# A change to a kernel

A Trainium2 kernel in raw Bass. Each change is traced through the code before it is run; then its result is given, and at the end why.

## The inputs

From the reference program:

~~~python
D_MODEL = 1024
BATCH = 1
SEQ = 512
DEPTH = 2
N_A_LAYERS = DEPTH // 2
N_B_LAYERS = DEPTH - N_A_LAYERS
EPS = 1e-6
CHUNK = 128
A_WIDTH = 2 * D_MODEL
A_GROUP_WIDTH = 256
A_GROUPS = A_WIDTH // A_GROUP_WIDTH
HEAD_DIM = 128
DILATED_GROUPS = ((128, 1), (512, 4), (2048, 16))
N_GROUPS = len(DILATED_GROUPS)
Q_HEADS_PER_GROUP = D_MODEL // HEAD_DIM
KV_HEADS_PER_GROUP = 2
Q_PER_KV = Q_HEADS_PER_GROUP // KV_HEADS_PER_GROUP
N_Q_HEADS = N_GROUPS * Q_HEADS_PER_GROUP
N_KV_HEADS = N_GROUPS * KV_HEADS_PER_GROUP
B_WIDTH = Q_HEADS_PER_GROUP * HEAD_DIM
BAND = 128
DEPTH_2 = 1
HEAD_DIM_2 = 64
FOX_HEADS = 8
DIFF_HEADS = 4
FOX_WIDTH = FOX_HEADS * HEAD_DIM_2
DIFF_WIDTH = DIFF_HEADS * 2 * HEAD_DIM_2
MIX_WIDTH = FOX_WIDTH + DIFF_WIDTH
IN_WIDTH = 3 * FOX_WIDTH + FOX_HEADS + 3 * DIFF_WIDTH
D_FF = ((8 * D_MODEL // 3 + 255) // 256) * 256
BLOCK_Q = 128
_drawn_inputs = setup_inputs
def setup_inputs(seed=0):
    out = dict(first_inputs(seed))
    for name, value in second_inputs(seed + 1).items():
        if name != "x":
            out[name + "_2"] = value
    return out
def setup_inputs(seed=0):
    import zlib
    import numpy as np
    out = dict(_drawn_inputs(seed))
    spreads = {}
    factors = {'a_ada_b': 8.0,
     'a_norm_g': 4.894,
     'a_sgu_g': 8.0,
     'a_b_spatial': 8.0,
     'kv_ada_b': 8.0,
     'kv_norm_g': 8.0,
     'k_norm_g': 8.0,
     'b_ada_b': 8.0,
     'b_norm_g': 8.0,
     'b_q_norm_g': 8.0,
     'ln1_g_2': 42.424,
     'ln2_g_2': 42.761,
     'b_f_2': 192.487,
     'fox_qk_g_2': 59.235,
     'diff_qk_g_2': 64.0,
     'diff_lam_2': 3.196,
     'diff_norm_g_2': 200.0}
    for name, (base, spread) in spreads.items():
        noise = np.random.default_rng([zlib.crc32(name.encode()), seed]).standard_normal(out[name].shape)
        drawn = base * np.exp(spread * noise) if base else spread * noise
        out[name] = __import__('jax').numpy.asarray(drawn.astype(out[name].dtype))
    for name, factor in factors.items():
        out[name] = (out[name] * factor).astype(out[name].dtype)
    return out
~~~

## The kernel

This version passes the check below. Parts that the changes do not touch are left out, as marked.

~~~python
import math
import numpy as np
import concourse.bass as bass
from concourse import mybir
from concourse.alu_op_type import AluOpType as ALU
F32 = mybir.dt.float32
F32R = mybir.dt.float32r
ACT = mybir.ActivationFunctionType
AX = mybir.AxisListType.X
P = 128
TOK = 512
TB = TOK // P
# ... lines 13 to 23 left out
FF1, FF2 = 16, 6
# ... lines 25 to 37 left out
W_DN2 = W_GU2 + FF2
W_END = W_DN2 + 4
# ... lines 40 to 78 left out
def program(nc, d):
# ... lines 80 to 90 left out
    KB = 1024
# ... lines 92 to 95 left out
    w_raw = [at(f"w_raw{s}", [P, 2048], take(8 * KB)) for s in range(2)]
# ... lines 97 to 109 left out
    w_hi = [at(f"w_hi{s}", [P, 2048], off_whi[s], F32R) for s in range(2)]
    w_lo = [at(f"w_lo{s}", [P, 2048], off_wlo[s], F32R) for s in range(2)]
# ... lines 112 to 228 left out
    def sem(name):
        return nc.alloc_semaphore(name)
# ... lines 231 to 233 left out
    w_loaded = [sem("w_loaded0"), sem("w_loaded1")]
# ... lines 235 to 242 left out
    hi_done, lo_done, lo_half_done = sem("hi_done"), sem("lo_done"), sem("lo_half_done")
    mm_done, acc_freed, v_gelu_done = sem("mm_done"), sem("acc_freed"), sem("v_gelu_done")
    gains_ready, ws_ready = sem("gains_ready"), sem("ws_ready")
    lam_part, lam_exp, lam_ready = sem("lam_part"), sem("lam_exp"), sem("lam_ready")
    sq_ready, sq_added, qsq_ready = sem("sq_ready"), sem("sq_added"), sem("qsq_ready")
    qlo_ready, half_zeroed, half_ready = sem("qlo_ready"), sem("half_zeroed"), sem("half_ready")
    sum_done, ln_done, y0_done, half_done = sem("sum_done"), sem("ln_done"), sem("y0_done"), sem("half_done")
    newton_done, rstd_done = sem("newton_done"), sem("rstd_done")
    gs_done, hx_done, hhi_done, hlo_done = sem("gs_done"), sem("hx_done"), sem("hhi_done"), sem("hlo_done")
    hx_start = sem("hx_start")
    xghi_done, xglo_done, shift_ready = sem("xghi_done"), sem("xglo_done"), sem("shift_ready")
    bias_done, bias_ready, pre_normed = sem("bias_done"), sem("bias_ready"), sem("pre_normed")
    v_sums_done, v_stat_dve, v_stat_act = sem("v_sums_done"), sem("v_stat_dve"), sem("v_stat_act")
    v_staged, mix_done, mix_freed = sem("v_staged"), sem("mix_done"), sem("mix_freed")
    gelu_done, tanh_done, uz_done = sem("gelu_done"), sem("tanh_done"), sem("uz_done")
    y_done, yhi_done, ylo_done = sem("y_done"), sem("yhi_done"), sem("ylo_done")
    qk_done, s_freed, max_done, exp_done = sem("qk_done"), sem("s_freed"), sem("max_done"), sem("exp_done")
    apart_done, spread_done, joint_step, far_ready, far_exp = sem("apart_done"), sem("spread_done"), sem("joint_step"), sem("far_ready"), sem("far_exp")
    p_ready, turn_done, v_placed = sem("p_ready"), sem("turn_done"), sem("v_placed")
    pt_act, pv_done = sem("pt_act"), sem("pv_done")
    z_exp, z_freed, z_part = sem("z_exp"), sem("z_freed"), sem("z_part")
    head_out, ybhi_done, yblo_done = sem("head_out"), sem("ybhi_done"), sem("yblo_done")
    wf_zeroed, wfhi_done, wflo_done, fg_done = sem("wf_zeroed"), sem("wfhi_done"), sem("wflo_done"), sem("fg_done")
    fgate_act, fgate_dve, c_masked_done, dist_scaled = sem("fgate_act"), sem("fgate_dve"), sem("c_masked_done"), sem("dist_scaled")
    cum_stored, c_row_loaded = sem("cum_stored"), sem("c_row_loaded")
# ... lines 268 to 273 stand in the diff
    def norm2(t, mi):
        return N_2 + 4 * t + max(0, t - 1) + mi
    def norm_d(a):
        return N_2 + (8, 13, 18, 19)[a]
    UNITS2 = [(kind, qb) for qb in range(TB) for kind in (2, 0, 1)]
    def ge(eng, semaphore, value):
        if not isinstance(value, int) or value > 0:
            eng.wait_ge(semaphore, value)
    V_CHUNKS = (*range(2, 8), *range(W_KV + 1, W_B, 2), *(W_Q2 + 3 * t + 2 for t in range(4)))
    def weights_at(u, par):
        if isinstance(u, int) and 2 * u + par in V_CHUNKS:
            return wv_hi[par], wv_lo[par]
        return w_hi[par], w_lo[par]
    def next_chunk(u, par):
        return (u, 1) if par == 0 else (u + 1, 0)
    def dilated(tile):
        return tile.rearrange("p (i r) -> p r i", r=4)
    def four(tile):
        return tile.rearrange("p (r i) -> p r i", r=4)
    def natural(tile, b):
        return four(tile)[:, :, 32 * b:32 * b + 32]
    TURNS = [[(0, P), (1, 0), (1, P), (2, 0)], [(2, P), (3, 0), (3, P)]]
    TURNS += [[(c, lo) for c in pair for lo in (2 * P, 3 * P)] for pair in ((0, 1), (2, 3))]
    def s_reads(u):
        before = sum(2 if kind == 2 else 1 for kind, qb in UNITS2[:u])
        return before, before % 2
    block = nc.Block()
    with block:
        @block.sync
        def _(sp):
            weights, ada_weights = d["weights"], d["ada"]
            def load(u, par, used=2048):
                src = weights[bass.ds(2 * u + par, 1), :, 0:used].rearrange("a p n -> p (a n)")
                sp.lower_ap_dma(src)
                ge(sp, lo_done, 2 * u + par - 3)
                sp.dma_start(w_raw[par][:, 0:used], src).then_inc(w_loaded[par], 16)
            def ada_row(k):
                src = ada_weights[bass.ds(k, 1), :, :].rearrange("a p n -> p (a n)")
                sp.lower_ap_dma(src)
                return src
            def ada_v_loads(u, par):
                for e in range(UNITS_V):
                    k = 2 * UNITS_V * u + UNITS_V * par + e
                    src = ada_row(k)
                    if isinstance(u, int) and k < UNITS_V:
                        sp.wait_ge(up_done, 12)
                    else:
                        sp.wait_ge(ada_done, k - 3)
                    sp.dma_start(ada_v[e][:, :], src).then_inc(ada_v_loaded[e], 16)
            def ada_loads(u, par):
                for e in range(UNITS_UZ):
                    k = 2 * UNITS_UZ * u + UNITS_UZ * par + e + FIRST_UZ_UNIT
                    src = ada_row(k)
                    if not (isinstance(u, int) and k < FIRST_UZ_UNIT + 2):
                        sp.wait_ge(ada_done, k - 1)
                    sp.dma_start(ada_raw[e][:, :], src).then_inc(ada_loaded[e], 16)
            def ada_out_loads(u, par):
                for e in range(UNITS_OUT):
                    k = 2 * UNITS_OUT * u + UNITS_OUT * par + e + FIRST_OUT_UNIT
                    src = ada_row(k)
                    if isinstance(u, int) and par == 0:
                        sp.wait_ge(ada_done, FIRST_OUT_UNIT - 1 + min(e, 1))
                        if e == 2:
                            sp.wait_ge(mix_done, AT)
                    else:
                        sp.wait_ge(ada_done, k - 3)
                    sp.dma_start(ada_out[e][:, :], src).then_inc(ada_out_loaded[e], 16)
            def ada_up_load(kt):
                if kt >= UP:
                    sp.wait_ge(up_done, 2 * (kt - UP) + 2)
                sp.dma_start(ada_up[kt % UP][:, :, :].rearrange("p e k -> p (e k)"), d["ada_first"][kt]).then_inc(ada_up_loaded[kt % UP], 16)
            sp.dma_start(c_in[:, :], d["c"]).then_inc(c_loaded, 16)
            for half in range(2):
                sp.dma_start(x[:, 4 * half:4 * half + 4, :], d["x"][:, 4 * half:4 * half + 4, :]).then_inc(x_loaded[half], 16)
            sp.dma_start(vecs[:, :], d["vecs"]).then_inc(vecs_loaded, 16)
            def first_load(half):
                for par in range(2):
                    part = slice(1024 * half, 1024 * half + 1024)
                    sp.dma_start(w_first[par][:, 4 * half:4 * half + 4, :].rearrange("p k n -> p (k n)"), weights[par][:, part])\
# ... lines 353 to 360 left out
            for par in range(2):
                load(1, par)
            ada_v_loads(0, 0)
            sp.dma_start(csil[1][:, :], d["c_2"][0].partition_broadcast(P)).then_inc(c2_loaded, 16)
            sp.dma_start(consts[:, :], d["tiles"]).then_inc(consts_loaded, 16)
            sp.dma_start(ws_t[:, :, :], d["spatial"]).then_inc(ws_loaded, 16)
            sp.dma_start(lam_rows[:, :], d["diff_lam_2"][0].rearrange("a b -> (a b)").partition_broadcast(P)).then_inc(small_loaded, 16)
            sp.dma_start(bf_col[:, :], d["b_f_2"].rearrange("a h -> h a")).then_inc(small_loaded, 16)
            sp.dma_start(wf_raw[:, :, :], d["forget"]).then_inc(small_loaded, 16)
            sp.dma_start(b_sp[:, :, :], d["a_b_spatial"][0].rearrange("g t -> (g t)").partition_broadcast(P)
                         .rearrange("p (g t) -> p g t", g=GROUPS)).then_inc(small_loaded, 16)
            load(2, 0)
            ada_v_loads(0, 1)
            load(2, 1)
            ada_v_loads(1, 0)
            ada_v_loads(1, 1)
            with sp.Fori(3, W_UZ // 2 + 1) as u:
                for par in range(2):
                    load(u, par)
                    ada_v_loads(u - 1, par)
            for par in range(2):
                load(W_UZ // 2 + 1, par)
                ada_loads(0, par)
            with sp.Fori(W_UZ // 2 + 2, W_OUTA // 2 + 1) as u:
                for par in range(2):
                    load(u, par)
                    ada_loads(u - W_UZ // 2 - 1, par)
            for par in range(2):
                load(W_OUTA // 2 + 1, par)
                ada_out_loads(0, par)
            with sp.Fori(W_OUTA // 2 + 2, W_KV // 2 + 1) as u:
                for par in range(2):
                    load(u, par)
                    ada_out_loads(u - W_OUTA // 2 - 1, par)
            for w in range(W_KV + 2, W_KV + 6):
                load(*divmod(w, 2))
            sp.wait_ge(acc_freed, 2 * W_KV - 12)
            for r in range(4):
                for b in range(4):
                    sp.dma_start(v_b[32 * r:32 * r + 32, b, 0:256], v_turn[32 * b:32 * b + 32, r, :]).then_inc(v_placed, 16)
            with sp.Fori(W_KV // 2 + 3, W_Q2 // 2) as u:
                for par in range(2):
                    load(u, par)
            with sp.Fori(W_Q2 // 2, W_DN2 // 2) as u:
# ... lines 405 to 410 stand in the diff
                sp.dma_start(d["out"][:, m, :], x[:, m, :]).then_inc(stored, 16)
            sp.wait_ge(stored, 16 * KT)
        @block.gpsimd
        def _(pool):
            def stage(j, par):
                ge(pool, mix_done, j - 1)
                nc.gpsimd.tensor_tensor(v_stage[par][:, :, :], v[:, :, bass.ds(j * P, P)],
                                        v_stat[:, 5, :].unsqueeze(2).broadcast_to([P, TB, P]), ALU.mult).then_inc(v_staged, 1)
            def sum_squares(k, total, tile):
                for m in range(1, KT - 1):
                    pool.wait_ge(sq_ready, 8 * k + m + 1)
                    if m > 1:
                        pool.wait_ge(sq_added, 6 * k + m - 1)
                    nc.gpsimd.tensor_tensor(total, tile(0) if m == 1 else total, tile(m), ALU.add).then_inc(sq_added, 1)
            nc.gpsimd.memset(one_row[:, :], 1.0).then_inc(one_ready, 1)
            nc.gpsimd.memset(idle[:, :].bitcast(F32), 0.0).then_inc(idle_ready, 1)
            nc.gpsimd.memset(half_r[:, :].bitcast(F32), 0.0).then_inc(half_zeroed, 1)
            nc.gpsimd.memset(eps_tile[:, :], EPS)
            nc.gpsimd.memset(ones_r[:, :].bitcast(F32), 1.0).then_inc(ones_ready, 1)
            pool.wait_ge(half_zeroed, 1)
            pool.wait_ge(ones_ready, 1)
            for e in range(2):
                if e:
                    pool.wait_ge(half_ready, 1)
                part = slice(64 * e, 64 * e + 64)
                nc.gpsimd.memset(half_r[part, part].bitcast(F32), 1.0).then_inc(half_ready, 1)
            pool.wait_ge(half_ready, 2)
            pool.wait_ge(v_stat_dve, 3)
            stage(0, 0)
            stage(1, 1)
            with pool.Fori(1, AT // 2) as i:
                for par in range(2):
                    stage(2 * i + par, par)
            sum_squares(1, sq_sum[:, :], lambda m: sq_a[m % 2][:, :])
            def quarters(m):
                pool.wait_ge(exp_done, 4 * m + 4)
                ge(pool, spread_done, m)
                stats = row_stat[:, 0, :, :].rearrange("p k n -> p (k n)").unsqueeze(1).broadcast_to([P, 4, 16])
                nc.gpsimd.tensor_tensor(row_apart[:, :, :], stats, own_quarter.unsqueeze(2).broadcast_to([P, 4, 16]), ALU.mult).then_inc(apart_done, 1)
            pool.wait_ge(blocks_loaded, 16)
            for m in range(QH):
                quarters(m)
            pool.wait_ge(pv_done, 4 * QH)
            nc.gpsimd.memset(wf_hi[:, :, :].bitcast(F32), 0.0).then_inc(wf_zeroed, 1)
# ... lines 455 to 460 stand in the diff
            def to_hi(u, par, used=2048):
                act.wait_ge(w_loaded[par], 16 * u)
                if not (isinstance(u, int) and 2 * u + par == 2):
                    act.wait_ge(mm_done, 4 * u + 2 * par - 2)
                nc.scalar.activation(weights_at(u, par)[0][:, 0:used], w_raw[par][:, 0:used], ACT.Copy).then_inc(hi_done, 1)
            def rstd_start(k, total, count, whole=False):
                act.wait_ge(sum_done, k + 1)
                ge(act, rstd_done if whole else newton_done, k)
                nc.scalar.activation(y0[:, :], total, ACT.Ln, scale=1.0 / count, bias=eps_col).then_inc(ln_done, 1)
                act.wait_ge(ln_done, k + 1)
                nc.scalar.activation(y0[:, :], y0[:, :], ACT.Exp, scale=-0.5).then_inc(y0_done, 1)
                act.wait_ge(y0_done, k + 1)
                if not whole:
                    act.wait_ge(rstd_done, k)
                nc.scalar.activation(y0_half[:, :], y0[:, :], ACT.Square, scale=math.sqrt(0.5 / count)).then_inc(half_done, 1)
            def square(src, hi, full, bias=0.0):
                nc.scalar.activation(hi[:, :], src[:, :], ACT.Square, bias=bias)
                nc.scalar.activation(full[:, :], src[:, :], ACT.Square, bias=bias).then_inc(qsq_ready, 1)
            def h_round(e, shift, dilate, kts=range(KT), h=h_hi):
                for kt in kts:
                    act.wait_ge(hx_done, 8 * e + kt + 1)
                    src, dst = hx[kt % 2][:, :], h[:, kt, :]
                    nc.scalar.activation(four(dst) if dilate else dst, dilated(src) if dilate else src, ACT.Identity,
                                         bias=mods[:, shift + kt:shift + kt + 1]).then_inc(hhi_done, 1)
            def x_round(i, m, dilate=False):
                act.wait_ge(gs_done, (1, 3, 4)[i])
                if dilate:
                    nc.scalar.activation(four(h_hi[:, m, :]), dilated(x[:, m, :]), ACT.Identity, scale=gscale[:, m:m + 1]).then_inc(xghi_done, 1)
                else:
                    nc.scalar.activation(xg_hi[:, m, :], x[:, m, :], ACT.Identity, scale=gscale[:, m:m + 1]).then_inc(xghi_done, 1)
# ... lines 491 to 503 left out
            for kt in range(KT):
                if kt == KT - 1:
                    to_hi(1, 0)
# ... lines 507 to 509 left out
                nc.scalar.activation(h_full[:, kt, :], x_n[:, kt, :], ACT.Identity, bias=shift, scale=gain).then_inc(hx_done, 1)
                act.wait_ge(hx_done, kt + 1)
                nc.scalar.activation(h_hi[:, kt, :], h_full[:, kt, :], ACT.Copy).then_inc(hhi_done, 1)
# ... lines 513 to 531 left out
            to_hi(1, 1)
# ... lines 533 to 535 left out
            to_hi(2, 0)
            v_chunk(1, 0)
            v_chunk(1, 1)
            for u in range(2, W_UZ // 2):
                for par in range(2):
                    to_hi(*next_chunk(u, par))
# ... lines 542 to 544 left out
            nc.scalar.activation(v_stat[:, 1, :], v_stat[:, 0, :], ACT.Ln, scale=1.0 / AW, bias=eps_col).then_inc(v_stat_act, 1)
            act.wait_ge(v_stat_act, 1)
            nc.scalar.activation(v_stat[:, 2, :], v_stat[:, 1, :], ACT.Exp, scale=-0.5).then_inc(v_stat_act, 1)
            act.wait_ge(v_stat_act, 2)
            nc.scalar.activation(v_stat[:, 3, :], v_stat[:, 2, :], ACT.Square, scale=math.sqrt(0.5 / AW)).then_inc(v_stat_act, 1)
            act.wait_ge(lam_part, 2)
            nc.scalar.activation(lam_two[:, :], lam_two[:, :], ACT.Exp).then_inc(lam_exp, 1)
            def uz_pair(u):
                j = 2 * u - W_UZ
                for par in range(2):
                    to_hi(*next_chunk(u, par))
# ... lines 556 to 560 left out
                    nc.scalar.activation(tanh_z[:, :], G[2 * par + 1][:, :], ACT.Tanh, scale=0.5).then_inc(tanh_done, 1)
                    act.wait_ge(y_done, j + par + 1)
                    nc.scalar.activation(y_hi[:, j + par, :], mixed[par][:, :], ACT.Copy).then_inc(yhi_done, 1)
# ... lines 564 to 569 left out
            for m in range(KT):
                to_hi(*divmod(W_OUTA + m + 1, 2))
                if m == KT - 1:
                    to_hi(W_KV // 2, 1)
# ... lines 574 to 577 left out
            to_hi(W_KV // 2 + 1, 0)
# ... lines 579 to 582 left out
            to_hi(W_KV // 2 + 1, 1)
            rstd_start(N_K, NB[:, :], P, True)
            rstd_start(N_K + 1, NB[:, :], P)
            for c in range(1, NKV // 2):
                u = W_KV // 2 + c
                for par in range(2):
                    tiles = (4 * c + 2 * par - 4, 4 * c + 2 * par - 3)
                    if (c, par) != (1, 0):
                        to_hi(*next_chunk(u, par))
# ... lines 592 to 602 left out
            def head(n, p, mho, attend, project):
# ... lines 604 to 607 left out
                def z_start():
                    act.wait_ge(mm_done, 2 * w0)
                    act.wait_ge(acc_freed, 2 * w0 - 17)
                    nc.scalar.activation(z_t[:, :], G[1][:, :], ACT.Exp, scale=-1.0).then_inc(z_exp, 1)
                    if not (isinstance(n, int) and n < 3):
                        act.wait_ge(head_out, n - 2)
                    nc.scalar.activation(z_b[1 - p][:, :], G[1][:, :], ACT.Copy).then_inc(z_freed, 1)
# ... lines 615 to 624 left out
                def turn_copy(m, c):
# ... lines 626 to 628 left out
                    nc.scalar.activation(p_t[c % 2][:, 0:width], (T0, T1)[c % 2][:, 0:width], ACT.Copy).then_inc(pt_act, 1)
# ... lines 630 to 640 left out
                if project:
                    to_hi(u0, 1)
                else:
                    to_hi(*divmod(W_OUTB + 1, 2))
# ... lines 645 to 654 left out
                if project:
                    squares(1)
                    rstd_start(k + 1, NB[:, :], P)
                    to_hi(u0 + 1, 0)
# ... lines 659 to 664 left out
            def out_round(n, p, mho):
                act.wait_ge(head_out, n - 1)
                nc.scalar.activation(yb_hi[:, mho + 4 * p, :], yb[:, :], ACT.Copy).then_inc(ybhi_done, 1)
# ... lines 668 to 676 left out
            for c in range(4):
                if c < 3:
                    to_hi(*divmod(W_OUTB + c + 2, 2))
                else:
                    act.wait_ge(wf_zeroed, 2)
                    act.wait_ge(small_loaded, 64)
                    nc.scalar.activation(wf_hi[:, :, 0:8], wf_raw[:, :, :], ACT.Copy).then_inc(wfhi_done, 1)
                for m in (2 * c, 2 * c + 1):
                    if m == KT - 1:
                        to_hi(*divmod(W_Q2 + 1, 2))
# ... lines 687 to 701 left out
            nc.scalar.activation(gate_exp[:, :], gate_abs[:, :], ACT.Exp, scale=-1.0).then_inc(fgate_act, 1)
            to_hi(*divmod(W_Q2 + 2, 2))
# ... lines 704 to 709 left out
            def turn2_copy(n):
                act.wait_ge(turn2_done, n + 1)
                width = (UNITS2[n % 12][1] + 1) * P
                nc.scalar.activation(pt_2[n % 3][:, 0:width], T0[:, 0:width], ACT.Copy).then_inc(pt2_done, 1)
            def fox_round(a):
                act.wait_ge(pv2_done, 12 * a + 12)
                nc.scalar.activation(m_hi[:, a, :], AD[:, :], ACT.Copy).then_inc(mhi_done, 1)
# ... lines 717 to 721 left out
            def diff_round(a):
                act.wait_ge(rstd_done, norm_d(a) + 1)
                nc.scalar.activation(m_hi[:, 4 + a, :], d_out[:, :], ACT.Copy).then_inc(mhi_done, 1)
# ... lines 725 to 734 left out
            to_hi(*divmod(W_Q2 + 3, 2))
# ... lines 736 to 738 left out
            for t in range(1, 5):
# ... lines 740 to 742 left out
                for u in range(12):
# ... lines 744 to 746 left out
                    if project and u == 8:
                        to_hi(*divmod(w0 + 3, 2))
# ... lines 749 to 752 left out
                    for e in range(sets):
                        ex = nc.scalar.activation(s_2[n % 3][:, e, 0:width], s_2[n % 3][:, e, 0:width], ACT.Exp, scale=-1.0,
# ... lines 755 to 762 left out
                    if t == 4 and u == 5:
                        to_hi(*divmod(W_OUT2 + 1, 2))
                    if project and u == 1:
                        to_hi(*divmod(w0 + 1, 2))
# ... lines 767 to 775 left out
                    if project and u == 4:
                        to_hi(*divmod(w0 + 2, 2))
# ... lines 778 to 783 left out
            for c in range(4):
                if c < 3:
                    to_hi(*divmod(W_OUT2 + c + 2, 2))
                for m in (2 * c, 2 * c + 1):
                    if m == KT - 1:
                        to_hi(W_GU1 // 2, 1)
# ... lines 790 to 793 left out
            to_hi(W_GU1 // 2 + 1, 0)
            def gate_up(u, f, par, first):
                shifted = isinstance(u, int) and par == 0
                if shifted:
                    act.wait_ge(pre_normed, 4)
                    nc.scalar.activation(tanh_g[0][:, :], pre[0][:, :], ACT.Tanh).then_inc(tanhg_done, 1)
                else:
                    if not isinstance(u, int):
                        to_hi(*next_chunk(u, par))
                    act.wait_ge(mm_done, 4 * u + 2 * par + 1)
                    ge(act, gulo_done, f + first - 1)
                    nc.scalar.activation(tanh_g[par][:, :], G[2 * par][:, :], ACT.Tanh, scale=0.5).then_inc(tanhg_done, 1)
                if shifted:
                    act.wait_ge(pre_normed, 6)
                else:
                    act.wait_ge(acc_freed, 4 * u + 2 * par - 14)
                nc.scalar.activation(gu_hi[:, f, :], gu[par][:, :], ACT.Copy).then_inc(guhi_done, 1)
            for par in range(2):
                gate_up(W_GU1 // 2, par, par, 0)
            with act.Fori(W_GU1 // 2 + 1, W_DN1 // 2) as u:
                for par in range(2):
                    gate_up(u, 2 * (u - W_GU1 // 2) + par, par, 0)
            with act.Fori(W_DN1 // 2, W_GU2 // 2) as u:
                for par in range(2):
                    to_hi(*next_chunk(u, par))
# ... lines 819 to 826 stand in the diff
                return tile.bitcast(F32)
            def stt(out, in0, scalar, in1, op0, op1, **more):
                return nc.vector.scalar_tensor_tensor(out, in0, scalar, in1, op0, op1, **more)
            def to_lo(u, par, used=2048):
                dve.wait_ge(hi_done, 2 * u + par - 1)
                ge(dve, lo_done, 2 * u + par - 2)
                hi, lo = weights_at(u, par)
                nc.vector.tensor_tensor(lo[:, 0:used], w_raw[par][:, 0:used], f32(hi[:, 0:used]), ALU.subtract).then_inc(lo_done, 1)
            def to_lo_half(u, par, half):
                dve.wait_ge(hi_done, 2 * u + par - 1)
                dve.wait_ge(lo_done, 2 * u + par - 2)
                part = slice(1024 * half, 1024 * half + 1024)
                return nc.vector.tensor_tensor(w_lo[par][:, part], w_raw[par][:, part], f32(w_hi[par][:, part]), ALU.subtract)
            def unit(k, tile, cond):
                stt(tile[:, :], tile[:, :], 1.0, csil[cond][:, :], ALU.mult, ALU.mult,
                    accum_out=mods[:, bass.ds(k + FIRST_MODS, 1)]).then_inc(ada_done, 1)
            def ada_v_units(u, par):
                for e in range(UNITS_V):
                    dve.wait_ge(ada_v_loaded[e], 16 * (2 * u + par + 1))
                    unit(2 * UNITS_V * u + UNITS_V * par + e, ada_v[e], 0)
            def ada_units(j, cond):
                for e in range(UNITS_UZ):
# ... lines 849 to 854 left out
            def add_bias(lo, hi):
                dve.wait_ge(ada_done, hi - FIRST_MODS)
                nc.vector.tensor_tensor(mods[:, lo:hi], mods[:, lo:hi], mod_bias[:, lo:hi], ALU.add).then_inc(mods_ready, 1)
            def gain(e, scale, g, have):
                dve.wait_ge(mods_ready, have)
                dve.wait_ge(hx_done, 8 * e)
                stt(gscale[:, :], mods[:, scale:scale + 8], 1.0, vecs[:, g:g + 8], ALU.add, ALU.mult).then_inc(gs_done, 1)
                dve.wait_ge(gs_done, e)
            def rstd_end(k, total, count, rstd=rstd):
                dve.wait_ge(half_done, k + 1)
                stt(y0_half[:, :], total, count * EPS, y0_half[:, :], ALU.add, ALU.mult).then_inc(newton_done, 1)
# ... lines 866 to 874 left out
            def newton(k, count):
                dve.wait_ge(half_done, k + 1)
                stt(y0_half[:, :], NB[:, :], count * EPS, y0_half[:, :], ALU.add, ALU.mult).then_inc(newton_done, 1)
# ... lines 878 to 880 left out
            def shifted(out, acc, shift, gain, seen):
                nc.vector.tensor_scalar(out, acc, shift, gain, ALU.add, ALU.mult).then_inc(pre_normed, 1)
# ... lines 883 to 886 left out
            def x_norm(k, e, first):
# ... lines 888 to 891 left out
                stt(y0_half[:, :], NB[:, :], DM * EPS, y0_half[:, :], ALU.add, ALU.mult).then_inc(newton_done, 1)
# ... lines 893 to 897 left out
            def h_rest(e, kt, shift, dilate, h=(h_hi, h_lo)):
# ... lines 899 to 902 left out
                stt(lo, src, mods[:, shift + kt:shift + kt + 1], hi, ALU.add, ALU.subtract).then_inc(hlo_done, 1)
# ... lines 904 to 923 left out
            def shift_sum(i, n):
                dve.wait_ge(bias_done, i + 1)
                sums = AD[:, 0:2 * n].rearrange("p (h e) -> p h e", e=2)
                nc.vector.tensor_reduce(w_shift[:, 0:n], sums, AX, ALU.add).then_inc(bias_ready, 1)
# ... lines 928 to 933 left out
            def update_x(m, acc, gate, mm, n, dilate=False):
                dve.wait_ge(mm_done, mm)
                xm = dilated(x[:, m, :]) if dilate else x[:, m, :]
                stt(xm, four(acc) if dilate else acc, mods[:, bass.ds(m + gate, 1)], xm, ALU.mult, ALU.add).then_inc(acc_freed, n)
            def up_unit(kt):
# ... lines 939 to 944 left out
                nc.vector.tensor_tensor(mods[:, pair], mods[:, pair], mod_bias[:, pair], ALU.add).then_inc(up_out, 1)
                dve.wait_ge(up_out, kt + 1)
                stt(gscale[:, kt:kt + 1], mods[:, SCALE_A + 2 * kt:SCALE_A + 2 * kt + 1], 1.0, vecs[:, G_A + kt:G_A + kt + 1],
                    ALU.add, ALU.mult).then_inc(gsa_done, 1)
            for i in range(KT // 2):
                dve.wait_ge(sq_ready, 2 * i + 2)
                nc.vector.tensor_tensor(sq_first[2 * i][:, :], sq_first[2 * i][:, :], sq_first[2 * i + 1][:, :], ALU.add)\
# ... lines 952 to 966 left out
            to_lo(1, 0)
# ... lines 968 to 971 left out
            to_lo(1, 1)
# ... lines 973 to 981 left out
            to_lo(2, 0)
            ada_v_units(1, 0)
            ada_v_units(1, 1)
            for u in range(2, W_UZ // 2):
                for par in range(2):
                    to_lo(*next_chunk(u, par))
                    ada_v_units(u, par)
            dve.wait_ge(v_sums_done, 2 * GROUPS)
            nc.vector.tensor_reduce(v_stat[:, 0, :], v_sums[:, :, :], AX, ALU.add).then_inc(v_stat_dve, 1)
            dve.wait_ge(v_stat_act, 3)
            dve.wait_ge(v_stat_dve, 1)
            stt(v_stat[:, 4, :], v_stat[:, 0, :], AW * EPS, v_stat[:, 3, :], ALU.add, ALU.mult).then_inc(v_stat_dve, 1)
# ... lines 994 to 996 left out
            stt(neg_lam[:, :], lam_two[:, 1:2], -LAM_INIT, lam_two[:, 0:1], ALU.add, ALU.subtract).then_inc(lam_ready, 1)
            def uz_pair(u, cond):
                jj = 2 * u - W_UZ
                g = u - W_UZ // 2
                for par in range(2):
                    j = jj + par
                    to_lo(*next_chunk(u, par))
# ... lines 1004 to 1006 left out
                    stt(tanh_z[:, :], tanh_z[:, :], 1.0, G[2 * par + 1][:, :], ALU.add, ALU.mult).then_inc(acc_freed, 2)
# ... lines 1008 to 1011 left out
                    stt(mix, (T0, T1)[par][:, :].rearrange("p (c t) -> p c t", c=TB), vecs[:, bass.ds(j + G_SGU, 1)],
                        b_sp[:, bass.ds(g, 1), :].broadcast_to([P, TB, P]), ALU.mult, ALU.add).then_inc(mix_freed, 1)
# ... lines 1014 to 1031 left out
            for m in range(KT):
                u, par = divmod(W_OUTA + m, 2)
                ada_out_units(m, (0, 1))
                to_lo(*next_chunk(u, par))
# ... lines 1036 to 1039 left out
            to_lo(W_KV // 2, 1)
# ... lines 1041 to 1048 left out
            to_lo(W_KV // 2 + 1, 0)
# ... lines 1050 to 1059 left out
            for par in range(2):
                if par == 1:
                    to_lo(W_KV // 2 + 1, 1)
# ... lines 1063 to 1065 left out
            for c in range(1, NKV // 2):
                u = W_KV // 2 + c
                for par in range(2):
                    tiles = (4 * c + 2 * par - 4, 4 * c + 2 * par - 3)
                    if (c, par) != (1, 0):
                        to_lo(*next_chunk(u, par))
# ... lines 1072 to 1099 left out
            def head(n, p, mh, mho, attend, project):
# ... lines 1101 to 1107 left out
                def z_bound():
                    dve.wait_ge(z_exp, n)
                    nc.vector.tensor_scalar(z_t[:, :], z_t[:, :], FAR, 1.0, ALU.min, ALU.add).then_inc(z_part, 1)
# ... lines 1111 to 1118 left out
                def logits(c):
# ... lines 1120 to 1126 left out
                    stt(s_b[c][:, lo:256], bias_blocks[:, lo:256], slope(0), bank[:, lo:256], ALU.mult, ALU.add)
                    for g in (1, 2):
                        s = slice(P * (g + 1), P * (g + 2))
                        last = stt(s_b[c][:, s], bias_blocks[:, s], slope(g), bank[:, s], ALU.mult, ALU.add)
# ... lines 1131 to 1140 left out
                def joint_max():
# ... lines 1142 to 1146 left out
                    for side in range(2):
                        nc.vector.tensor_reduce(row_stat[:, 1, :, 4 * side:4 * side + 4].rearrange("p k e -> p e k"), spread_by[:, 1 - side], AX, ALU.add).then_inc(joint_step, 1)
# ... lines 1149 to 1153 left out
                def joint_weight():
# ... lines 1155 to 1157 left out
                    nc.vector.tensor_tensor(row_sum[:, :], row_far[:, 0, :], row_far[:, 1, :], ALU.add).then_inc(joint_step, 1)
# ... lines 1159 to 1189 left out
                if first:
                    to_lo(u0, 1)
                if attend:
                    joint_max()
                if project:
                    if not first:
                        to_lo(u0, 1)
# ... lines 1197 to 1224 left out
                if project:
                    if not attend:
                        to_lo(u0 + 1, 0)
# ... lines 1228 to 1230 left out
                    if attend:
                        to_lo(u0 + 1, 0)
                else:
                    z_divide(1, 2)
                    z_gate(2)
                    to_lo(*divmod(W_OUTB + 1, 2))
# ... lines 1237 to 1249 left out
            for c in range(4):
# ... lines 1251 to 1258 left out
                if c < 3:
                    to_lo(*divmod(w + 2, 2))
            x_rest(1, KT - 2)
            to_lo(*divmod(W_Q2 + 1, 2))
# ... lines 1263 to 1270 left out
            nc.vector.tensor_scalar(gate_min[:, :], T0[0:8, :], bf_col[:, :], 0.0, ALU.add, ALU.min).then_inc(fgate_dve, 1)
# ... lines 1272 to 1274 left out
            to_lo(*divmod(W_Q2 + 2, 2))
# ... lines 1276 to 1283 left out
            nc.vector.tensor_tensor_scan(cum[:, :], gate_one[:, :], gate_log[:, :], 0.0, ALU.mult, ALU.add).then_inc(fgate_dve, 1)
# ... lines 1285 to 1297 left out
            def least(out, score, bias, start, value):
                return nc.vector.tensor_tensor_reduce(out, score, bias, -1.0, start, ALU.add, ALU.min, value)
            def mask_rows(a):
                mask = consts[:, K_MASK:K_MASK + P].unsqueeze(1).broadcast_to([P, TB, P])
                for kind in range(2):
                    nc.vector.tensor_tensor(c_masked[2 * a + kind][:, :].rearrange("p (b k) -> p b k", b=TB),
                                            c_row[2 * a + kind].rearrange("p (b k) -> p b k", b=TB), mask, ALU.add)\
                        .then_inc(c_masked_done, 1)
            def logits2(n):
                a, u = divmod(n, 12)
# ... lines 1308 to 1330 left out
            def weights2(n):
                a, u = divmod(n, 12)
# ... lines 1333 to 1342 left out
                else:
# ... lines 1344 to 1346 left out
                    stt(p1, s_2[n % 3][:, 1, 0:width], lam_inv[:, 0:1], p1, ALU.mult, ALU.add).then_inc(p2_ready, 1)
# ... lines 1348 to 1357 left out
            to_lo(*divmod(W_Q2 + 3, 2))
# ... lines 1359 to 1365 left out
            for t in range(1, 5):
# ... lines 1367 to 1369 left out
                for u in range(13):
# ... lines 1371 to 1388 left out
                    if project and u in (2, 12):
                        to_lo(*divmod(w0 + (1 if u == 2 else 3), 2))
# ... lines 1391 to 1402 left out
                    if project and u == 6:
                        to_lo(*divmod(w0 + 2, 2))
# ... lines 1405 to 1408 left out
            to_lo_half(*divmod(W_OUT2 + 1, 2), 0).then_inc(lo_half_done, 1)
            weights2(47)
            to_lo_half(*divmod(W_OUT2 + 1, 2), 1).then_inc(lo_done, 1)
# ... lines 1412 to 1418 left out
            for c in range(4):
# ... lines 1420 to 1424 left out
                if c < 3:
                    to_lo(*divmod(w + 2, 2))
                    x_rest(2, 2 * c)
            x_rest(2, KT - 2)
            to_lo(W_GU1 // 2, 1)
# ... lines 1430 to 1432 left out
            def gate_up_first():
# ... lines 1434 to 1436 left out
                to_lo(W_GU1 // 2 + 1, 0)
                dve.wait_ge(bias_ready, 3)
                dve.wait_ge(acc_freed, 2 * W_GU1 - 14)
                nc.vector.tensor_scalar(pre[0][:, :], pre[0][:, :], w_shift[:, 0:1], 0.5, ALU.add, ALU.mult).then_inc(pre_normed, 1)
                dve.wait_ge(pre_normed, 4)
                dve.wait_ge(tanhg_done, 1)
                stt(tanh_g[0][:, :], tanh_g[0][:, :], 1.0, pre[0][:, :], ALU.add, ALU.mult).then_inc(pre_normed, 1)
                dve.wait_ge(pre_normed, 5)
                stt(gu[0][:, :], pre[1][:, :], w_shift[:, 1:2], tanh_g[0][:, :], ALU.add, ALU.mult).then_inc(pre_normed, 1)
                dve.wait_ge(guhi_done, 1)
                nc.vector.tensor_tensor(gu_lo[:, 0, :], gu[0][:, :], f32(gu_hi[:, 0, :]), ALU.subtract).then_inc(gulo_done, 1)
            def gate_up(u, f, par, first):
                if not isinstance(u, int):
                    to_lo(*next_chunk(u, par))
                dve.wait_ge(tanhg_done, f + first + 1)
                stt(tanh_g[par][:, :], tanh_g[par][:, :], 1.0, G[2 * par][:, :], ALU.add, ALU.mult).then_inc(acc_freed, 1)
                dve.wait_ge(mm_done, 4 * u + 2 * par + 2)
                dve.wait_ge(acc_freed, 4 * u + 2 * par - 15)
                stt(gu[par][:, :], tanh_g[par][:, :], 0.5, G[2 * par + 1][:, :], ALU.mult, ALU.mult).then_inc(acc_freed, 1)
                dve.wait_ge(guhi_done, f + first + 1)
                nc.vector.tensor_tensor(gu_lo[:, f, :], gu[par][:, :], f32(gu_hi[:, f, :]), ALU.subtract).then_inc(gulo_done, 1)
            gate_up_first()
            gate_up(W_GU1 // 2, 1, 1, 0)
            with dve.Fori(W_GU1 // 2 + 1, W_DN1 // 2) as u:
                for par in range(2):
                    gate_up(u, 2 * (u - W_GU1 // 2) + par, par, 0)
            with dve.Fori(W_DN1 // 2, W_GU2 // 2) as u:
                for par in range(2):
                    to_lo(*next_chunk(u, par))
                    update_x(2 * (u - W_DN1 // 2) + par, G[2 * par][:, :], GATE_2, 4 * u + 2 * par + 2, 2)
            with dve.Fori(W_GU2 // 2, W_DN2 // 2) as u:
                for par in range(2):
# ... lines 1469 to 1476 stand in the diff
        def _(pe):
            def mm(out, lhsT, rhs, start, stop):
                return nc.tensor.matmul(out, lhsT, rhs, start=start, stop=stop)
            def split(out, parts, n, pieces):
                for kt in pieces:
                    a_hi, a_lo, b_hi, b_lo = parts(kt)
                    mm(out, a_hi, b_hi, kt == 0, False)
                    mm(out, a_hi, b_lo, False, False)
                    last = mm(out, a_lo, b_hi, False, kt == n - 1)
                return last
            def columns(out, par, half, kts, hi, lo_kt, pieces=None):
                n = 256 if kts <= KT else P
                wh = w_hi[par][:, 0:kts * n].rearrange("p (k n) -> p k n", k=kts)
                wl = w_lo[par][:, 0:kts * n].rearrange("p (k n) -> p k n", k=kts)
                for kt in pieces or range(kts):
                    a_hi, a_lo = wh[:, kt, P * half:P * half + P], wl[:, kt, P * half:P * half + P]
                    mm(out, a_hi, hi[:, kt, :], kt == 0, False)
                    mm(out, a_hi, lo_kt(kt), False, False)
                    last = mm(out, a_lo, hi[:, kt, :], False, kt == kts - 1)
                return last
            def h_lo_of(kt):
                return h_lo[:, kt, :]
# ... lines 1499 to 1503 left out
            def chunk_ready(u, par):
                pe.wait_ge(lo_done, 2 * u + par - 1)
# ... lines 1506 to 1515 left out
            def shift_bias(i, par, halves, kts):
                pe.wait_ge(shift_ready, 2 * i + 2)
                wh = w_hi[par][:, :].rearrange("p (k n) -> p k n", k=KT)
                wl = w_lo[par][:, :].rearrange("p (k n) -> p k n", k=KT)
# ... lines 1520 to 1526 left out
            def raw_chunk(i, w, halves, hi, lo_kt, freed, k, norm, sq=sq):
                chunk_ready(*divmod(w, 2))
# ... lines 1529 to 1555 left out
            def v_pair(u, first=False):
                for par in range(2):
                    chunk_ready(u, par)
# ... lines 1559 to 1590 left out
            def uz_pair(u):
                jj = 2 * u - W_UZ
                for par in range(2):
                    j = jj + par
                    chunk_ready(u, par)
# ... lines 1596 to 1610 left out
            def out_a(u, first=False):
                for par in range(2):
                    m = 2 * u - W_OUTA + par
                    chunk_ready(u, par)
# ... lines 1615 to 1632 left out
            for c in range(NKV // 2):
# ... lines 1634 to 1636 left out
                else:
                    chunk_ready(w // 2, 0)
# ... lines 1639 to 1649 left out
                if c == 0:
                    chunk_ready(w // 2, 1)
# ... lines 1652 to 1660 left out
                chunk_ready(w // 2, 1)
# ... lines 1662 to 1668 left out
            def head(n, p, attend, project, prior):
# ... lines 1670 to 1673 left out
                def piece(mi):
                    if mi % 2 == 0:
                        chunk_ready(u0, mi // 2)
# ... lines 1677 to 1765 left out
            def values(m, q, c):
# ... lines 1767 to 1769 left out
                for n, (tile, lo) in enumerate(TURNS[c]):
                    weights = p_t[c % 2][:, P * n:P * n + P]
                    if c < 2:
                        last = mm(natural(AD[:, :], tile), v_b[:, tile - 1 + lo // P, P * q:P * q + P], weights, (c, n) == (0, 0), False)
                    else:
                        g = lo // P - 1
                        last = mm(AD[:, P * tile:P * tile + P], v_b[:, tile, P * (2 * g + q):P * (2 * g + q + 1)], weights, False, (c, n) == (3, 3))
# ... lines 1777 to 1779 left out
            def early_output(half, kts, heads):
                chunk_ready(*divmod(W_OUTB, 2))
# ... lines 1782 to 1797 left out
            def output(w0, hi, lo_kt, lo_made, rest, early, between=None):
                late = tuple(kt for kt in range(KT) if kt not in early)
                for c, kts in ((1, early), *((0, (kt,)) for kt in rest), (1, late), (2, range(KT)), (3, range(KT))):
# ... lines 1801 to 1803 left out
                    else:
                        chunk_ready(*divmod(w, 2))
                    if c == 0:
                        pe.wait_ge(lo_made, KT - len(rest) + rest.index(kts[0]) + 1)
                    for half in range(2):
                        if c >= 2:
                            pe.wait_ge(acc_freed, 2 * w + half - 19)
                        if between and c == 1 and kts is early and half == 0:
                            columns(G[2 * (w % 2) + half][:, :], w % 2, half, KT, hi, lo_kt, kts[:2])
                            between()
                            chunk_ready(*divmod(w, 2))
# ... lines 1815 to 1833 left out
            def scores2(n):
                a, u = divmod(n, 12)
# ... lines 1836 to 1853 left out
            def values2(n):
                a, u = divmod(n, 12)
# ... lines 1856 to 1950 left out
            def gate_up(u):
                for par in range(2):
                    chunk_ready(u, par)
# ... lines 1954 to 1959 left out
            chunk_ready(W_GU1 // 2, 1)
            for half in range(2):
                pe.wait_ge(acc_freed, 2 * W_GU1 + half - 17)
            for kt in range(KT):
                h_ready(4, kt)
                for half in range(2):
                    last = columns(G[2 + half][:, :], 1, half, KT, h_hi, h_lo_of, (kt,))
                    if kt == KT - 1:
                        last.then_inc(mm_done, 1)
            with pe.Fori(W_GU1 // 2 + 1, W_DN1 // 2) as u:
                gate_up(u)
            def down(u, first=False):
                for par in range(2):
                    chunk_ready(u, par)
                    pe.wait_ge(acc_freed, 4 * u + 2 * par - 18)
                    for piece in (range(FF1 - 2), range(FF1 - 2, FF1)):
                        if first and par == 0:
                            pe.wait_ge(gulo_done, piece[-1] + 1)
                        last = columns(G[2 * par][:, :], par, 0, FF1, gu_hi, gu_lo_of, piece)
                    last.then_inc(mm_done, 2)
            down(W_DN1 // 2, True)
            with pe.Fori(W_DN1 // 2 + 1, W_GU2 // 2) as u:
                down(u)
# ... lines 1983 to 1989 stand in the diff
                    if w == W_DN2:
                        pe.wait_ge(gulo_done, FF1 + piece[-1] + 1)
                    for half in range(2):
                        last = columns(G[2 * (w % 2) + half][:, :], w % 2, half, FF2, gu_hi, gu_lo_of, piece)
                        if piece[-1] == FF2 - 1:
                            last.then_inc(mm_done, 1)
INPUTS = ["c", "c_2", "a_b_spatial", "diff_lam_2", "b_f_2"]
def layout(inputs):
    src = {name: np.asarray(a) for name, a in inputs.items()}
    def kn(w):
        return w.reshape(-1, P, w.shape[1]).transpose(1, 0, 2)
    w_in_a, w_out_a, w_kv = kn(src["a_w_in"][0]), kn(src["a_w_out"][0]), kn(src["w_kv"])
    w_in_b, w_out_b = kn(src["b_w_in"][0]), kn(src["b_w_out"][0])
    w_in_2, w_out_2 = kn(src["w_in_2"][0]), kn(src["w_out_2"][0])
    w_gate, w_up, w_down = kn(src["w_gate_2"][0]), kn(src["w_up_2"][0]), kn(src["w_down_2"][0])
    chunks = []
    def span(w, lo, n=256):
        chunks.append([w[:, :, lo:lo + n]])
    def pair(wa, a, wb, b):
        chunks.append([wa[:, :, a:a + P], wb[:, :, b:b + P]])
    def gate_up(first, n):
        for f in range(first, first + n):
# ... lines 2012 to 2037 left out
    gate_up(FF1, FF2)
    for c in range(4):
        span(w_down[:, FF1:], 256 * c)
    weights = np.zeros((W_END, P, 2048), np.float32)
    for w, parts in enumerate(chunks):
        tile = np.concatenate(parts, axis=2)
        weights[w, :, 0:tile.shape[1] * tile.shape[2]] = tile.reshape(P, -1)
# ... lines 2045 to 2054 left out
    arrays.update(weights=weights, ada=np.stack(ada[FIRST_MODS:]), ada_first=ada_first, vecs=np.concatenate(rows, axis=0).T, tiles=tiles, blocks=blocks,
# ... lines 2056 to 2068 left out
~~~

## The check

Each version is built for the chip and then run in the instruction-level simulator with its race detector on. The run must end, and the outputs must be finite and agree with the reference within bounds. A version can fail by a data race, a semaphore race, a deadlock, NaN or inf, wrong values, a read of memory that it has not written, or a refusal by the build. The simulator fills memory that was never written with NaN and refuses most reads of bytes that still belong to an earlier tile. The race detector takes semaphore waits and drains, with what follows from them, as order. Queue order serves between TensorE's matmuls and transposes, except in the row-tile case below; on another engine it does not order a compute instruction's write after an earlier compute instruction's read, whatever the distance. It also counts as data races, when nothing orders them, two engines on one PSUM bank and 32-partition quadrant, reads included; two matmuls from different row tiles of one tiling mode into one bank and quadrant; and two Pool instructions in which different Q7 cores both read or both write the same 16 partitions, the cores being counted from each operand's start partition. A wait on an engine's compute instruction covers its earlier compute instructions. Most reads of SBUF or PSUM bytes last written under another tensor's name are refused, padding included.

## Change 1, to the kernel above

~~~diff
--- before.py
+++ after.py
@@ -268,6 +268,7 @@
     qk2_done, s2_freed, max2_part, exp2_done = sem("qk2_done"), sem("s2_freed"), sem("max2_part"), sem("exp2_done")
     inv2_done, p2_ready, turn2_done, pt2_done, pv2_done = sem("inv2_done"), sem("p2_ready"), sem("turn2_done"), sem("pt2_done"), sem("pv2_done")
     mhi_done, mlo_done, diff_freed = sem("mhi_done"), sem("mlo_done"), sem("diff_freed")
+    neg_done, rest_added = sem("neg_done"), [sem("rest_added0"), sem("rest_added1")]
     tanhg_done, gz_done, guhi_done, gulo_done = sem("tanhg_done"), sem("gz_done"), sem("guhi_done"), sem("gulo_done")
     N_X0, N_X1, N_K, N_Q, N_X2, N_2 = 0, 1, 2, 8, 32, 33
     N_X3 = N_2 + 20
@@ -405,6 +406,8 @@
                 for par in range(2):
                     load(u, par)
             for w in range(W_DN2, W_END):
+                if w == W_END - 1:
+                    sp.wait_ge(rest_added[1], 16)
                 load(*divmod(w, 2), FF2 * 256)
             for m in range(KT):
                 sp.wait_ge(acc_freed, 2 * W_DN2 - 15 + m)
@@ -455,6 +458,10 @@
             nc.gpsimd.memset(wf_lo[:, :, :].bitcast(F32), 0.0).then_inc(wf_zeroed, 1)
             sum_squares(2, sq_sum[:, :], lambda m: sq[m % 2][:, :])
             sum_squares(3, sq_sum[:, :], lambda m: sq[m % 2][:, :])
+            used = FF2 * 256
+            for w in range(W_DN2 + 1, W_END):
+                pool.wait_ge(neg_done, w - W_DN2)
+                pool.dma_start(w_lo[w % 2][:, 0:used].bitcast(F32), w_raw[w % 2][:, 0:used], accum_op=ALU.add).then_inc(rest_added[w % 2], 16)
         @block.scalar
         def _(act):
             eps_col = eps_tile[:, :]
@@ -819,8 +826,11 @@
             with act.Fori(W_GU2 // 2, W_DN2 // 2) as u:
                 for par in range(2):
                     gate_up(u, 2 * (u - W_GU2 // 2) + par, par, FF1)
+            used = FF2 * 256
             for w in range(W_DN2 + 1, W_END):
-                to_hi(*divmod(w, 2), FF2 * 256)
+                to_hi(*divmod(w, 2), used)
+                act.wait_ge(hi_done, w - 1)
+                nc.scalar.activation(w_lo[w % 2][:, 0:used], w_hi[w % 2][:, 0:used].bitcast(F32), ACT.Copy, scale=-1.0).then_inc(neg_done, 1)
         @block.vector
         def _(dve):
             def f32(tile):
@@ -1469,8 +1479,6 @@
                     gate_up(u, 2 * (u - W_GU2 // 2) + par, par, FF1)
             for c in range(4):
                 w = W_DN2 + c
-                if c < 3:
-                    to_lo(*divmod(w + 1, 2), FF2 * 256)
                 for half in range(2):
                     update_x(2 * c + half, G[2 * (w % 2) + half][:, :], GATE_2, 2 * w + half + 1, 1)
         @block.tensor
@@ -1983,7 +1991,10 @@
             with pe.Fori(W_GU2 // 2, W_DN2 // 2) as u:
                 gate_up(u)
             for w in range(W_DN2, W_END):
-                chunk_ready(*divmod(w, 2))
+                if w == W_DN2:
+                    chunk_ready(*divmod(w, 2))
+                else:
+                    pe.wait_ge(rest_added[w % 2], 32 if w == W_END - 1 else 16)
                 for half in range(2):
                     pe.wait_ge(acc_freed, 2 * w + half - 19)
                 for piece in (range(FF2 - 2), range(FF2 - 2, FF2)) if w == W_DN2 else (range(FF2),):
~~~

### Trace

**Step 1, the hunks in order.**
- Semaphores: adds `neg_done` and `rest_added[0..1]`.
- SP, final loads: before `load` of `w = W_END - 1`, adds `sp.wait_ge(rest_added[1], 16)`. This touches `w_raw[1]`.
- Pool tail: for `w` in W_DN2+1 .. W_END-1, waits `neg_done`, then an accumulating DMA adds `w_raw[w%2][:, 0:1536]` into `w_lo[w%2]`, with `rest_added[w%2]` += 16.
- ACT tail: after each `to_hi`, waits `hi_done >= w-1` and writes `w_lo[w%2]` = -`w_hi[w%2]`, incrementing `neg_done`.
- DVE tail: removes `to_lo` for the last three chunks, along with its waits on `hi_done` and `lo_done` and its `lo_done` increment.
- PE tail: for the three later chunks, `chunk_ready` becomes a wait on `rest_added[w%2]`, 16, 16 and then 32.

**Step 2, numbers.** Write D for W_DN2. D is even, since the loops end at `W_DN2 // 2` and the next chunk is `(D//2, 0)`. W_END = D+4, so the last chunks are D, D+1, D+2 and D+3 with parities 0, 1, 0, 1. `used` = 6·256 = 1536 columns, inside the 2048 of each tile.

**Step 3, the ACT negation.** Does the self-wait match? The first counted chunk is 2 (`to_hi(1, 0)`), bringing `hi_done` to 1, so chunk w brings it to w-1. `act.wait_ge(hi_done, w - 1)` therefore covers the write of `w_hi[w%2]` just issued. Could PE still be reading `w_lo[w%2]` for chunk w-2? `to_hi` waits `mm_done >= 4u+2par-2` = 2w-2. Chunk w' leaves `mm_done` at 2w'+2, so chunk w-2 leaves exactly 2w-2. For w = D+1 that is 2D, the end of chunk D-1. The old low-part reads are closed by that wait, and the older DVE write lies before them through `chunk_ready`.

**Step 4, the Pool DMA.** Is the operation legal? The Trainium skill's DMA page gives accumulation to the GpSimd (SWDGE) queue only, and this is issued from `pool`. Both sides are SBUF and viewed as F32, so there is no cast. The same page warns that an accumulate must not meet another access of its destination bytes. The earlier writer is the negation, ordered by `neg_done >= w-D`: 1, 2, 3 for the three chunks. The later reader is PE, which waits for the full 16 or 32. `w_raw` landed before `to_hi` read it, so `neg_done` carries that as well. The arithmetic is -hi + raw, the same residue as `to_lo`.

**Step 5, sharing of `rest_added[1]`.** Chunks D+1 and D+3 both use it. Could increments for D+3 meet the wait of 16 for D+1? The D+3 DMA needs `neg_done >= 3`, which needs `mm_done >= 2(D+3)-2 = 2D+4`, reached only after PE finished D+1. Two DMAs are never in flight on it together. `rest_added[0]` has one DMA only.

**Step 6, reuse of `w_raw`.** Load D+2 overwrites `w_raw[0]`, last read for chunk D by ACT and by DVE's retained `to_lo`. Load D+3 overwrites `w_raw[1]`, now read by the Pool DMA for D+1; the new `rest_added[1] >= 16` covers that reader. However, `load` also holds a wait of its own, which step 7 counts.

**Step 7, who still raises `lo_done`.** `load` has `ge(sp, lo_done, 2 * u + par - 3)`, that is `lo_done >= w-3`, and the diff leaves this line alone. `ge` skips only non-positive integers, so it really waits here. The counts:
- Chunk 2's `to_lo(1, 0)` makes 1, chunk 3 makes 2, and chunk w makes w-1. `chunk_ready`'s `lo_done >= w-1` agrees.
- The split chunk W_OUT2+1 gives only one `lo_done`: its first half increments `lo_half_done`, its second `lo_done`. So the count is not shifted.
- The last remaining `to_lo` is in the last trip of `dve.Fori(W_GU2 // 2, W_DN2 // 2)`, par 1: u = D/2-1, `next_chunk` = (D/2, 0), chunk D. It leaves `lo_done` = D-1.
- The following loop `for c in range(4)` formerly made D, D+1 and D+2. Now it makes none. The Pool DMA raises `rest_added`, and the ACT negation raises `neg_done`; neither raises `lo_done`.

The final loads run as follows:

| w | wait on `lo_done` | available |
|---|---|---|
| D | D-3 | yes |
| D+1 | D-2 | yes |
| D+2 | D-1 | yes, chunk D |
| D+3 | D | maximum is D-1 |

**Step 8, could an omitted line supply the missing increment?** The DVE tail after the last Fori is wholly printed: after the change it holds only `update_x`, whose increments go to `acc_freed`. An extra increment earlier would have put `chunk_ready`'s w-1 and `to_lo`'s w-2 off by one everywhere, contradicting the numbering those waits use. So the fourth load never issues.

**Step 9, what follows.** SP passes `rest_added[1] >= 16` after chunk D+1's DMA, then stops inside `load` at `lo_done >= D`. ACT stops in `to_hi` for D+3: `w_loaded[1]` does not receive its last 16. `neg_done` stays at 2, so Pool's third wait, for 3, holds. PE waits for `rest_added[1] >= 32`, and DVE's c = 3 updates wait for `mm_done`. The output stores stand behind SP's blocked load, so no output leaves either.

**Step 10, remaining place: PE for D+1 and D+2.** The `acc_freed` wait stays, 2w+half-19, and for D+2 `update_x` still supplies it with one increment per half. `rest_added` implies the high part too, since the negation read `w_hi` after `hi_done`. Nothing fails there before the stall.

**Step 11, weighing.** The new accesses are ordered by the printed waits up to chunk D+2. The certain fault, on every schedule, is the unchanged `lo_done >= D` in the load of D+3 against a semaphore that now ends at D-1. The forecast is a hang, with SP, ACT, Pool, PE and DVE all waiting. The smaller remaining doubt is some builder rule on an F32 DMA write into bytes that matmuls read as F32R; the printed code already fills `half_r` and `wf_hi` through F32 views, though by memset.

Verdict before the run: it deadlocks (chance of passing: 3 in 100).

### Result

The version deadlocked.

~~~text
DeadlockException: Deadlock detected!
simulate(): machine quiescent with 7 timeline(s) still parked — deadlock:
  The program has branches, so an instruction said to be still to come may never run.
  Core 0: SP is stuck at I-685 (DMACopy, kernel.py:310): lo_done (Sem142) is 103 and must be >= 104. Everything found on this core that adds to it has run; DVE I-5464 (TensorTensor, kernel.py:844) is the last in program order.
  Core 0: ACT is stuck at I-2728 (EventSemaphore, just before kernel.py:472): w_loaded1 (Sem110) is 832 and must be >= 848. SP I-685 (DMACopy, kernel.py:310) would add 16, but SP is stuck at it.
  Core 0: PL is stuck at I-831 (DMACopy, kernel.py:464): neg_done (Sem229) is 2 and must be >= 3. ACT I-2731 (Activation, kernel.py:833) would add 1, but comes 2 instructions after I-2728, where ACT is stuck.
  Core 0: DVE is stuck at I-5503 (TensorScalarPtr, kernel.py:839): mm_done (Sem144) is 214 and must be >= 215. PE I-10888 (Matmult, kernel.py:1487) would add 1, but comes 18 instructions after I-10870, where PE is stuck; 1 more instruction would add to it.
  Core 0: PE is stuck at I-10870 (EventSemaphore, just before kernel.py:1487): rest_added1 (Sem231) is 16 and must be >= 32. PL I-831 (DMACopy, kernel.py:464) would add 16, but PL is stuck at it.
~~~

## Trying a fix

Step 7 found this: SP I-685 is the load of chunk W_DN2+3, so `lo_done` 104 is W_DN2 and 103 its final W_DN2-1. The loop's `rest_added[1]` wait already covers `w_raw[1]`'s last readers. Only this load must drop the obsolete count.

~~~diff
--- before.py
+++ after.py
@@ -307,5 +307,6 @@
                 src = weights[bass.ds(2 * u + par, 1), :, 0:used].rearrange("a p n -> p (a n)")
                 sp.lower_ap_dma(src)
-                ge(sp, lo_done, 2 * u + par - 3)
+                if not (isinstance(u, int) and 2 * u + par == W_END - 1):
+                    ge(sp, lo_done, 2 * u + par - 3)
                 sp.dma_start(w_raw[par][:, 0:used], src).then_inc(w_loaded[par], 16)
             def ada_row(k):
~~~

The last load then waits only for `rest_added[1] >= 16`. That covers the Pool DMA's read of `w_raw[1]` and, through `neg_done`, ACT's read in `to_hi`. ACT, Pool, PE, DVE and the stores can follow in turn, and `rest_added[1]` reaches 32 only after both waits for 16. The remaining risk is a race or a value fault hidden by the stall, chiefly the F32 accumulate into F32R operands. The printed orders argue against a race. Chance of passing: 88 in 100.

The patched version passed the check.

The run confirms that the last load needs no `lo_done` count beside the wait for `rest_added[1]`, and that the later waits and the values hold in the simulator (the patched version was not run on a chip). The patch cures the fault, adds no order and keeps the whole change. The loop over the final loads could instead have issued the last copy by a plain `sp.dma_start`.

## Why change 1 failed

A wait for at least a count can pass only if the remaining instructions raise the semaphore that far; this is semaphore arithmetic from the code. Before the change, `to_lo(*divmod(w + 1, 2), FF2 * 256)` in the DVE tail fed the wait inside `load`. The Trainium skill's page on debugging hangs names unsatisfiable semaphore waits as a cause, so a chip would hang too (not run).

The trace in hindsight. The forecast was right, and by the real cause. Step 7 decided it, and the stalls that step 9 derived match all five printed engines.

Step 8 reasoned about left-out lines when it excluded an earlier extra increment; the printed final count confirms it. The results also settle step 11's doubt about an F32 DMA into F32R bytes as far as build and simulator go, because Pool's DMA for chunk W_DN2+1 completed and the patched version passed. They settle nothing about the chip.

To carry over. When a change removes the instructions that raise a counting semaphore, list every remaining wait on it, including waits inside shared helpers such as `load`, and compare each awaited value with the count that can still be reached by increments that do not themselves stand behind that wait.
